# A change to a kernel

A Trainium2 kernel in raw Bass. Each change is traced through the code before it is run; then its result is given, and at the end why.

## The inputs

From the reference program:

~~~python
D_MODEL = 1024
BATCH = 1
SEQ = 2048
DEPTH = 1
CTX_LEN = 256
GRID_W = 64
EXPAND = 2
MIX_WIDTH = EXPAND * D_MODEL
HGRN_WIDTH = MIX_WIDTH // 2
FOURIER_WIDTH = MIX_WIDTH - HGRN_WIDTH
HGRN_HEAD_DIM = 128
HGRN_HEADS = HGRN_WIDTH // HGRN_HEAD_DIM
FOURIER_GROUPS = 4
FOURIER_GROUP_DIM = FOURIER_WIDTH // FOURIER_GROUPS
IN_WIDTH = 5 * HGRN_WIDTH + 2 * FOURIER_WIDTH
CHUNK = 32
POS_BASE = 10000.0
EPS = 1e-6
F_MIN = 1e-6
kernel_name = "hybrid_hgrn2_fnet_prefix"
F32 = jnp.float32
_drawn_inputs = setup_inputs
def setup_inputs(seed: int = 0) -> dict:
    key = jax.random.key(seed)
    ks = jax.random.split(key, 14)
    d = D_MODEL
    nrm = lambda k, s: jax.random.normal(k, s, dtype=F32)
    return {
        "x": nrm(ks[0], (BATCH, SEQ, d)),
        "c": nrm(ks[1], (BATCH, d)),
        "ctx": nrm(ks[2], (BATCH, CTX_LEN, d)),
        "c_ctx": nrm(ks[3], (d,)),
        "norm_w": 1.0 + 0.02 * nrm(ks[4], (DEPTH, d)),
        "w_ada": 0.5 * d ** -0.5 * nrm(ks[5], (DEPTH, d, 3 * d)),
        "b_ada": 0.01 * nrm(ks[6], (DEPTH, 3 * d)),
        "w_in": d ** -0.5 * nrm(ks[7], (DEPTH, d, IN_WIDTH)),
        "lower_bounds": 1.0 + 0.1 * nrm(ks[8], (2, DEPTH, HGRN_WIDTH)),
        "hgrn_norm_w": 1.0 + 0.02 * nrm(ks[9], (DEPTH, HGRN_WIDTH)),
        "w_fourier": FOURIER_GROUP_DIM ** -0.5 * nrm(ks[10], (DEPTH, FOURIER_GROUPS, FOURIER_GROUP_DIM, FOURIER_GROUP_DIM)),
        "b_fourier": 0.01 * nrm(ks[11], (DEPTH, FOURIER_WIDTH)),
        "w_out": MIX_WIDTH ** -0.5 * nrm(ks[12], (DEPTH, MIX_WIDTH, d)),
        "final_norm_w": 1.0 + 0.02 * nrm(ks[13], (d,)),
    }
def setup_inputs(seed=0):
    import zlib
    import numpy as np
    out = dict(_drawn_inputs(seed))
    spreads = {}
    factors = {'ctx': 51.148,
     'c_ctx': 64.0,
     'norm_w': 8.0,
     'b_ada': 8.0,
     'hgrn_norm_w': 27.864,
     'b_fourier': 51.017,
     'final_norm_w': 7.815}
    for name, (base, spread) in spreads.items():
        noise = np.random.default_rng([zlib.crc32(name.encode()), seed]).standard_normal(out[name].shape)
        drawn = base * np.exp(spread * noise) if base else spread * noise
        out[name] = __import__('jax').numpy.asarray(drawn.astype(out[name].dtype))
    for name, factor in factors.items():
        out[name] = (out[name] * factor).astype(out[name].dtype)
    return out
~~~

## The kernel

This version passes the check below. Parts that the changes do not touch are left out, as marked.

~~~python
from contextlib import ExitStack
from dataclasses import dataclass
import concourse.bass as bass
import numpy as np
from concourse import mybir
from concourse.alu_op_type import AluOpType as ALU
F32 = mybir.dt.float32
F32R = mybir.dt.float32r
U8 = mybir.dt.uint8
ACT = mybir.ActivationFunctionType
AX = mybir.AxisListType
P = 128
D = 1024
SEQ = 2048
CTX = 256
GRID_W = 64
KT = D // P
HEADS = 8
HG = HEADS * P
FG = 4
FC = 256
FW = FG * FC
MIX = HG + FW
NT = SEQ // P
GRP = 512
NG = SEQ // GRP
# ... lines 27 to 30 left out
DMA = 16
# ... lines 32 to 35 left out
def wait_count(engine, sem, n):
    if n > 0:
        engine.wait_ge(sem, n)
def row_on_all(ap_1d, n):
    return ap_1d.rearrange("(o n) -> o n", o=1).to_broadcast([P, n])
class Room:
    def __init__(self, nc, stage):
        self.nc, self.stage, self.stack, self.sems = nc, stage, ExitStack(), []
# ... lines 44 to 47 left out
    def clear(self, pool, but=()):
# ... lines 49 to 54 left out
    def at(self, name, shape, offset, dt=F32):
        return self.nc.alloc_sbuf_tensor_at(f"{self.stage}_{name}", shape, dt, offset=offset)
# ... lines 57 to 59 left out
    def ps(self, name, shape=(P, GRP), dt=F32):
        return self.stack.enter_context(self.nc.psum_tensor(f"{self.stage}_{name}", list(shape), dt))
    def sem(self, name):
        s = self.stack.enter_context(self.nc.semaphore(f"{self.stage}_{name}"))
        self.sems.append(s)
        return s
PIECES = {
# ... lines 67 to 74 left out
W = 256
H_GROUP = KT * GRP * 4
N_BLOCKS = HG // W
KB = 1024
WORK = 78 * KB
HALF_LINE = 64
@dataclass
class Handover:
# ... lines 83 to 87 left out
    s_out: object
    gate_row_done: object
    gate_added: object
    gate_out: object
    product: object
# ... lines 93 to 99 stand in the diff
    keys_stored: int
# ... lines 101 to 107 stand in the diff
    HC = KT * CTX * 4
    VALUE_BLOCK = (0, 1, 5, 14)
    BLOCK_V3, BLOCK_F, BLOCK_Q = 6, 12, 13
# ... lines 111 to 113 left out
    EVENS, ODDS = 3, 2
# ... lines 115 to 117 left out
    WAVE_FILL = len(FILLS)
    FIRST_FILL = WAVE_FILL + (EVENS + ODDS) * FG
    UNITS = 3 * NG
    LAST_FILL = FIRST_FILL + UNITS
# ... lines 122 to 147 left out
    state = r.at("state", [P, 2, P], work + 59392)
# ... lines 149 to 156 left out
    token_raw, token_lo = ([[r.at(f"{n}{o}{i}", [P, GRP], at + 2 * KB, dt) for i, at in enumerate(places)]
                            for o, places in enumerate((even_at, odd_at))] for n, dt in (("token_raw", F32), ("token_lo", F32R)))
    here = [r.at(f"here{i}", [P, GRP], spare + 2 * KB * i) for i in range(2)]
    both = [r.at(f"both{i}", [P, GRP], spare + (4 + 2 * i) * KB) for i in range(2)]
    there = r.at("there", [P, GRP + 1], spare + 8 * KB)
# ... lines 162 to 167 stand in the diff
    stage2 = [r.at(f"stage2{b}", [P, D], h_base + (NG + 3) * H_GROUP + 4096 * b) for b in range(4)]
    stage_c = [r.at(f"stage_c{b}", [P, D], hc_base + HC + 4096 * b) for b in range(CT)]
    row0 = [r.at(f"row0{b}", [P, H], h_base + 2048 * b) for b in range(4)]
# ... lines 171 to 186 left out
    cond_in, small_in, masks_in_sem, col_in = (r.sem(n) for n in ("cond_in", "small_in", "masks_in", "col_in"))
# ... lines 188 to 190 left out
    stored = [r.sem(f"stored{i}") for i in range(2)]
# ... lines 192 to 227 left out
    def _(pool):
        pool.memset(ident[:], 0.0).then_inc(cleared, 1)
# ... lines 230 to 233 left out
        for i in range(PAIRS):
            at, k = i // KT * GRP, i % KT
            pool.wait_ge(paired, i + 1)
            pool.dma_start(tokens[0][k * P:(k + 1) * P, at:at + GRP], both[i % 2][:]).then_inc(pair_stored[i % 2], DMA)
            pool.dma_start(tokens[1][k * P:(k + 1) * P, at:at + GRP], here[i % 2][:]).then_inc(pair_stored[i % 2], DMA)
        for i in range(2):
            pool.wait_ge(pair_stored[i], PAIRS * DMA)
        pool.wait_ge(mid_stored, EVENS * DMA)
        pool.dma_start(mid_rows[:], waves_mid[0:FG, :]).then_inc(mid_here, DMA)
        pool.dma_start(mid_low_rows[:], waves_mid[FG:2 * FG, :]).then_inc(mid_here, DMA)
        pool.wait_ge(mid_here, 2 * DMA)
        pool.tensor_tensor(mid_rows[:], mid_rows[:], mid_low_rows[:], ALU.add).then_inc(mid_folded, 1)
        pool.wait_ge(mid_folded, 1)
        pool.tensor_tensor(mid_half[:, 0:GRP], mid_rows[:, 0:GRP], mid_rows[:, HALF:GRP:-1], ALU.add)
        pool.tensor_copy(mid_half[:, GRP:GRP + 1], mid_rows[:, GRP:GRP + 1]).then_inc(mid_folded, 1)
        pool.wait_ge(mid_folded, 2)
        pool.tensor_tensor(mid_rows[:, 0:GRP], mid_rows[:, 0:GRP], mid_rows[:, HALF:GRP:-1], ALU.subtract).then_inc(mid_folded, 1)
        pool.wait_ge(mid_folded, 3)
# ... lines 252 to 257 stand in the diff
            if t >= NT:
                at = (t - NT) * P
# ... lines 260 to 268 left out
        def load_block(at, p):
            wait_count(sp, lo_done, p)
            sp.dma_start(raw[:], w_view[:, :, at:at + W]).then_inc(w_here, DMA)
# ... lines 272 to 275 left out
        def load_gate(j):
# ... lines 277 to 281 left out
            sp.dma_start(raw[:], ada_view[:, :, at:at + W]).then_inc(w_here, DMA)
# ... lines 283 to 756 left out
    def _(pe):
# ... lines 758 to 838 left out
        def wave_step(s):
            odd, j, k = step_of(s)
            size = ODD_N if odd else EVEN_N
            high, whole, low = slot(s)
# ... lines 843 to 846 left out
            for group in range(FG):
# ... lines 848 to 850 left out
                done = mm3(nc, bank[n_fill % 4][:, 0:size], w_high[k][:, group, :], w_low[k][:, group, :], high[:, 0:size], low[:, 0:size],
# ... lines 852 to 854 left out
            if not odd:
# ... lines 856 to 859 left out
                done = nc.tensor.matmul(ps_mid[0:FG, :], w_mid[:, k, 0:FG], low[:, 0:size], start=False, stop=k == KT - 1)
# ... lines 861 to 939 left out
        for f in range(KT):
            value_fill(NB - 1, f)
            if f == 1:
# ... lines 943 to 949 stand in the diff
MID = BASE // 2
LEVELS = (BASE, 16, 32, 64)
MASKED = 3
def score_masks():
    s, t = np.arange(P)[:, None], np.arange(P)[None, :]
    masks = np.zeros((P, 2, MASKED, P), np.uint8)
# ... lines 956 to 962 left out
class Leaving:
# ... lines 964 to 970 left out
    w_here: object
    all_products: int
# ... lines 973 to 979 stand in the diff
    PARTS = [slice(at, at + 32) for at in range(0, P, 32)]
    PIECE_SLOT = (0, 1, 0, 1, 0)
    PIECES_OF = [[(name, h + 1) for name in OF_NEXT] + [(name, h) for name in OF_THIS] for h in range(HEADS - 2)]
    PIECES_OF += [[(name, HEADS - 1) for name in OF_NEXT] + [("gate_f", HEADS - 2)],
                  [("gate_a", HEADS - 2)] + [(name, HEADS - 1) for name in OF_THIS]]
# ... lines 985 to 988 left out
    HC, VALUES, QUERY_W, RAW, GATE_W, OUT_ROWS, LITTLE = (work + i * KB for i in (60, 44, 28, 0, 8, 24, 76))
    row = 2 * KB
    def piece(n, offset):
        return r.at(n, [P, GRP], offset)
    def tiles(n, offset):
        return r.at(n, [P, TPG, P], offset)
# ... lines 995 to 998 left out
    query = [[piece(f"query{d}{b}", at + d * row) for b, at in enumerate((VALUES + 6 * row, RAW))] for d in range(2)]
    key = [[piece(f"key{d}{b}", at + d * row) for b, at in enumerate((HC + 6 * row, RAW + 2 * row))] for d in range(2)]
    value = [[tiles(f"value{d}{b}", at + d * row) for b, at in enumerate((VALUES, GATE_W + 4 * row))] for d in range(2)]
    gate = [piece(f"gate{d}", VALUES + (2 + d) * row) for d in range(2)]
    inverse = [piece(f"inverse{d}", VALUES + (4 + d) * row) for d in range(2)]
    first_half = [piece(f"first_half{d}", QUERY_W + (1 + d) * row) for d in range(2)]
# ... lines 1005 to 1011 stand in the diff
    ps = [[by_tile[6 + d], by_tile[d], by_tile[2 + d]] for d in range(2)]
    w_here = r.sem("w_here")
    hi_done, lo_done = r.sem("hi_done"), r.sem("lo_done")
    proj_done, proj_copied = r.sem("proj_done"), r.sem("proj_copied")
# ... lines 1016 to 1021 stand in the diff
    totalled = [r.sem(f"totalled{d}") for d in range(2)]
    copied = [r.sem(f"copied{d}") for d in range(2)]
# ... lines 1024 to 1035 left out
    def group_of(d, g):
        return g if d == 0 else NG - 1 - g
# ... lines 1038 to 1048 left out
        at = 2 * GRP // BASE - 2 * GRP // b
# ... lines 1050 to 1055 left out
    def _(pool):
# ... lines 1057 to 1060 left out
        pool.wait_ge(handed.product, handed.wave_fills)
        name, head = PIECES_OF[0][0]
        pool.dma_start(raw[:], w_view[:, :, bass.ds(PIECES[name][0] + head * P, P)]).then_inc(w_here, DMA)
        pool.wait_ge(handed.product, handed.first_fills)
        for d in range(2):
            pool.memset(first_half[d][:], 0.0).then_inc(near_cleared, 1)
# ... lines 1067 to 1073 stand in the diff
            if h == 2:
                for d in range(2):
                    pool.wait_ge(product[d], PROD * NG * h)
                    pool.wait_ge(o_stored[d], NG * h * DMA)
                front_room.clear(pool)
        turn(HEADS - 1)
    @block.sync
    def _(sp):
        def start_state(h):
            for d in range(2):
                wait_count(sp, chained[d], CHAIN * NG * h)
                sp.dma_start(state[d][:, TPG, :], states[d][bass.ds(h * P, P), :]).then_inc(start_here[d], DMA)
        def load(h, g, parts=("key", "value", "query")):
            for d in range(2):
                t = group_of(d, g) * GRP
                sem, b = loaded[d][g % 2], g % 2
                if "key" in parts:
                    sp.dma_start(key[d][b][:], scratch[key_names[d]][bass.ds(h * P, P), t:t + GRP]).then_inc(sem, DMA)
# ... lines 1092 to 1094 left out
                if "query" in parts:
                    sp.dma_start(query[d][b][:], scratch["query"][bass.ds(h * P, P), t:t + GRP]).then_inc(sem, DMA)
        def first_loads():
            for o_stage in range(2):
                sp.wait_ge(handed.stored[o_stage], handed.keys_stored)
# ... lines 1100 to 1134 left out
    def _(pe):
        def project_half(h, g, slot):
# ... lines 1137 to 1149 left out
            for k in range(half * KT // 2, (half + 1) * KT // 2):
                done = mm3(nc, ps_proj[unit % 2][:], hi[b][:, k, :], lo[b][:, k, :],
# ... lines 1152 to 1155 left out
        def tile(ap, t):
            return ap[:, t * P:(t + 1) * P]
        def step(h, g, last):
            n, b = NG * h + g, g % 2
            project_half(h, g, 0)
            for d in range(2):
                wait_count(pe, loaded[d][b], (2 * h + g // 2 + 1) * LOADS * DMA)
                wait_count(pe, operand[d], OPS * n + 1)
                for t in range(TPG):
                    for part in PARTS:
                        for half, keys in enumerate((first_half[d], key[d][b])):
                            done = nc.tensor.matmul(half_block(ps[d][0][part, t, part], d, half), tile(keys, t)[:, part],
# ... lines 1168 to 1173 left out
            for i in range(2):
                for d in range(2):
# ... lines 1176 to 1180 left out
                    for t in range(TPG):
                        for part in PARTS:
                            done = nc.tensor.matmul(meeting(ps[d][BANK_OF[i]][part, t, part], d, LEVELS[i]), tile(key[d][b], t)[:, part],
# ... lines 1184 to 1186 left out
            for i, size in ((2, 32), (3, 64)):
                for d in range(2):
                    wait_count(pe, operand[d], OPS * n + 2 + i)
                for t in range(TPG):
                    for pair in range(P // (2 * size)):
                        for d in range(2):
                            s, q = (2 * pair, 2 * pair + 1) if d == 0 else (2 * pair + 1, 2 * pair)
                            s, q = slice(s * size, (s + 1) * size), slice(q * size, (q + 1) * size)
                            done = nc.tensor.matmul(ps[d][2][s, t, q], tile(key[d][b], t)[:, s], tile(query[d][b], t)[:, q],
                                                    start=True, stop=True)
                            if t == TPG - 1 and pair == P // (2 * size) - 1:
                                done.then_inc(product[d], 1)
                project_half(h, g, 3 + i)
            project_half(h, g, 7)
            for d in range(2):
                wait_count(pe, operand[d], OPS * n + OPS)
                wait_count(pe, copied[d], MASKED * n + 1)
                for t in range(TPG):
                    done = nc.tensor.transpose(ps[d][0][:, t, :], tile(key[d][b], t), ident[:])
                done.then_inc(product[d], 1)
            project_half(h, g, 8)
            for d in range(2):
                wait_count(pe, key_t_copied[d], n + 1)
                wait_count(pe, copied[d], MASKED * n + 2)
                for t in range(TPG):
                    done = nc.tensor.matmul(ps[d][1][:, t, :], key_t[d][:, t, :], value[d][b][:, t, :], start=True, stop=True)
                done.then_inc(product[d], 1)
            project_half(h, g, 9)
            for d in range(2):
                wait_count(pe, copied[d], MASKED * n + MASKED)
# ... lines 1217 to 1226 stand in the diff
        pe.wait_ge(handed.s_copied, HEADS)
        for h in range(HEADS - 1):
# ... lines 1229 to 1233 left out
    def _(act):
# ... lines 1235 to 1259 left out
        def step(h, g, last):
# ... lines 1261 to 1269 left out
            for d in range(2):
                wait_count(act, product[d], PROD * n + OUT)
                wait_count(act, o_stored[d], n * DMA)
                if n == 0:
                    for sem in handed.stored:
                        act.wait_ge(sem, handed.all_stored)
                nc.scalar.activation(o[d][:], ps[d][2][:], ACT.Copy).then_inc(o_copied[d], 1)
# ... lines 1277 to 1288 left out
    def _(v):
# ... lines 1290 to 1293 left out
        def split_due(h, g, level):
            for j in range(len(PIECES_OF[h]) - 1):
                step, slot = [(i, slot) for i, slots in enumerate(SLOTS_OF[h]) for slot in slots][2 * NG * j + 2]
# ... lines 1297 to 1304 stand in the diff
        def prepare(h, g, part):
            n, b = NG * h + g, g % 2
            for d in range(2):
                if part == 0:
# ... lines 1309 to 1311 left out
                elif part == 1:
                    wait_count(v, gated[d], GATED * n + 1)
                    nc.vector.tensor_scalar(gate[d][:], key[d][b][:], -1.0, 1.0, ALU.mult, ALU.add).then_inc(gated[d], 1)
# ... lines 1315 to 1317 left out
                elif part < 3 + MID - 1:
# ... lines 1319 to 1322 left out
                    wait_count(v, gated[d], GATED * n + part)
# ... lines 1324 to 1328 left out
        def first_operands(h, g):
            n, b = NG * h + g, g % 2
            for d in range(2):
# ... lines 1332 to 1335 left out
                near = in_blocks(first_half[d][:], d)
                nc.vector.tensor_tensor(near[:, :, 0:MID - 1], ks[:, :, 0:MID - 1], f[:, :, 1:MID], ALU.mult)
                nc.vector.tensor_copy(near[:, :, MID - 1], ks[:, :, MID - 1])
                nc.vector.tensor_tensor(ks[:, :, 0:MID - 1], ks[:, :, 0:MID - 1], f[:, :, 1:MID], ALU.mult)
                nc.vector.tensor_tensor(ks[:, :, MID:BASE], ks[:, :, MID:BASE], inv[:, :, MID:BASE], ALU.mult).then_inc(operand[d], 1)
# ... lines 1341 to 1346 stand in the diff
                wait_count(v, operand[d], OPS * n + 1)
                nc.vector.tensor_tensor(qs, qs, f[:, :, 0:1].to_broadcast([P, GRP // BASE, BASE]), ALU.mult)
                nc.vector.tensor_tensor(ks, ks, f[:, :, BASE - 1:BASE].to_broadcast([P, GRP // BASE, BASE]), ALU.mult
                                        ).then_inc(operand[d], 1)
                wait_count(v, copied[d], MASKED * n)
                nc.vector.tensor_tensor(total_of(d, BASE), f[:, :, 0], f[:, :, BASE - 1], ALU.mult).then_inc(totalled[d], 1)
            if n == 0:
# ... lines 1354 to 1360 stand in the diff
                    tot = total_of(d, size).rearrange("p (n two o) -> p n two o", two=2, o=1)
                    shape = [P, GRP // (2 * size), size]
                    wait_count(v, product[d], PROD * n + 2 + i)
# ... lines 1364 to 1368 left out
                    wait_count(v, copied[d], MASKED * n + min(i + 1, MASKED - 1))
                    nc.vector.tensor_tensor(total_of(d, 2 * size), tot[:, :, 0, 0], tot[:, :, 1, 0],
# ... lines 1371 to 1377 stand in the diff
                if due is not None:
                    split_low(h, due)
# ... lines 1380 to 1386 stand in the diff
                    wait_count(v, start_here[d], (h + 1) * DMA)
                wait_count(v, product[d], PROD * n + 1)
                nc.vector.tensor_copy(state[d][:, 0, :], state[d][:, TPG, :]).then_inc(chained[d], 1)
            for j in range(TPG):
                for d in range(2):
                    t = j if d == 0 else TPG - 1 - j
                    wait_count(v, chained[d], CHAIN * n + j + 1)
                    if j == 0:
                        wait_count(v, product[d], PROD * n + INC)
                        wait_count(v, totalled[d], TOT * n + TOT)
                    nc.vector.scalar_tensor_tensor(state[d][:, j + 1, :], state[d][:, j, :], total_of(d, P)[:, j:j + 1],
                                                   ps[d][1][:, t, :], ALU.mult, ALU.add).then_inc(chained[d], 1)
# ... lines 1399 to 1408 left out
        v.wait_ge(handed.s_done, HEADS)
        for part in range(GATED + 1):
# ... lines 1411 to 1416 left out
    return Leaving(product=product, proj_done=proj_done, proj_copied=proj_copied, proj_stored=proj_stored, key_t_copied=key_t_copied,
                   o_copied=o_copied, o_stored=o_stored, w_here=w_here, all_products=PROD * NG * HEADS,
                   all_units=FIRST_UNIT[HEADS], units_of_head=FIRST_UNIT[1], steps=NG * HEADS)
HALF, QUART = SEQ // 2, SEQ // 4
TAIL_ROOM = 207 * KB + 256
SPARE = 12 * KB
MID_AT = 32
MID_K = 2 * MID_AT + FG
QT = QUART // P
def wave_tables():
# ... lines 1427 to 1437 left out
    last = np.zeros((FG, FC, FG))
    last[np.arange(FG), :, np.arange(FG)] = (-1.0) ** c / np.sqrt(SEQ * FC)
    by_row = lambda m: m.reshape(len(m), FC // P, P, -1).transpose(2, 0, 1, 3).reshape(P, -1)
    sign = (-1.0) ** np.arange(QUART)
    return (tab.reshape(-1, P, QUART).transpose(1, 0, 2).astype(np.float32),
# ... lines 1443 to 1449 stand in the diff
    F_FIRST = 6
    FOLD, SMALL_W, TAB = 0, 64 * KB + HALF_LINE, 80 * KB + 2 * HALF_LINE
    PARTS, ROWS, LITTLE = 144 * KB + 2 * HALF_LINE, 176 * KB + 3 * HALF_LINE, 204 * KB + 3 * HALF_LINE
    TAB_PLACE = (0, 2, 1, 3)
    def at(name, shape, offset, dt=F32):
        return r.at(name, shape, base + offset, dt)
    TIMES = (QT // 2, QT, QT // 2, QT)
    tab_hi = [at(f"tab_hi{a}", [P, TIMES[a], QUART], TAB + 16 * KB * TAB_PLACE[a], F32R) for a in range(4)]
    tab_raw, tab_lo = ([at(f"{n}{a}", [P, TIMES[a], QUART], TAB + 16 * KB * TAB_PLACE[a] + 8 * KB, dt) for a in range(4)]
                       for n, dt in (("tab_raw", F32), ("tab_lo", F32R)))
    u_slot = 4160
    u = [[at(f"u{i}{b}", [P, HALF + 1], FOLD + (2 * b + i) * u_slot) for b in range(2)] for i in range(2)]
# ... lines 1462 to 1469 stand in the diff
    w = at("w", [P, CC, FC], SMALL_W + 4 * KB)
    cw = at("cw", [P, FC], SMALL_W + 6 * KB)
    cw_hi, cw_lo = (at(n, [P, 2, FC], SMALL_W + HALF_LINE + (8 + 4 * i) * KB, F32R) for i, n in enumerate(("cw_hi", "cw_lo")))
    p_hi = [at(f"p_hi{a}", [P, QT, FC], PARTS + 4 * KB * a, F32R) for a in range(4)]
    p_lo = [at(f"p_lo{a}", [P, QT, FC], PARTS + 16 * KB + 4 * KB * a, F32R) for a in range(4)]
    sine = at("sine", [P, 2, QUART], ROWS)
    y = at("y", [P, SEQ], ROWS + 4 * KB)
    g = [at(f"g{c}", [P, SEQ], ROWS + (12 + 8 * c) * KB) for c in range(CC)]
    raw_sign_row, sign_row = at("raw_sign_row", [1, 2], LITTLE + 2 * KB + 288), at("sign_row", [1, 2], LITTLE + 2 * KB + 320, F32R)
    mid_hi, mid_lo = (at(n, [1, FC], LITTLE + i * KB, F32R) for i, n in enumerate(("mid_hi", "mid_lo")))
# ... lines 1480 to 1485 stand in the diff
    w_hi = [at(f"w_hi{k}", [P, D], w_slot(k), F32R) for k in range(2 * KT)]
    w_raw, w_lo = ([at(f"{n}{k}", [P, D], w_slot(k) + 4 * KB, dt) for k in range(2 * KT)] for n, dt in (("w_raw", F32), ("w_lo", F32R)))
# ... lines 1488 to 1496 left out
    res_gate, fnw, work, tmp = (at(n, [P, D], ROWS + (8 + 4 * i) * KB) for i, n in enumerate(("res_gate", "fnw", "work", "tmp")))
    row, col = (at(n, [P, H], ROWS + (24 + 2 * i) * KB) for i, n in enumerate(("row", "col")))
# ... lines 1499 to 1503 left out
    ps_p, ps_w = ([bank[i + j][:].rearrange("p (t n) -> p t n", t=2) for j in range(2)] for i in (4, 6))
    ps_mid_w = ps_w[1][0:FG, 1, :]
    ps_top = bank[4]
    ps_o = [bank[6:8], bank[4:6], bank[0:2]]
    ps_t = [bank[2 + i][:].rearrange("p (k n) -> p k n", n=P) for i in range(2)]
    def sems(*names):
# ... lines 1510 to 1516 stand in the diff
    half_done = r.sem("half_done")
    once_done, fold_done, fold_hi_done, fold_lo_done, set_once = sems("once_done", "fold_done", "fold_hi_done", "fold_lo_done", "set_once")
    table_hi_done, table_lo_done, signs_ready = sems("table_hi_done", "table_lo_done", "signs_ready")
    cw_done, cw_copied, cw_hi_done, cw_lo_done, mid_done, mid_hi_done, mid_lo_done = sems(
        "cw_done", "cw_copied", "cw_hi_done", "cw_lo_done", "mid_done", "mid_hi_done", "mid_lo_done")
    p_done, p_hi_done, p_lo_done = sems("p_done", "p_hi_done", "p_lo_done")
    y_done, sine_copied, combined, top_done, top_copied, y_gated = sems("y_done", "sine_copied", "combined", "top_done", "top_copied", "y_gated")
    w_here = [r.sem(f"w_here{k}") for k in range(2 * KT)]
    w_hi_done, w_lo_done = sems("w_hi_done", "w_lo_done")
    f_here = [r.sem(f"f_here{i}") for i in range(3)]
    f_hi_done, f_lo_done, f_used = sems("f_hi_done", "f_lo_done", "f_used")
    o_here, x_here, out_stored = ([r.sem(f"{n}{b}") for b in range(2)] for n in ("o_here", "x_here", "out_stored"))
    rows_here, hn_here, eps_set = sems("rows_here", "hn_here", "eps_set")
    summed, squared, reduced, rooted, inverted, scaled, gated, turned, a_hi_done, a_lo_done, a_used = sems(
        "summed", "squared", "reduced", "rooted", "inverted", "scaled", "gated", "turned", "a_hi_done", "a_lo_done", "a_used")
    coded, products_used, residual, row_squared, row_rooted, row_inverted, finished = sems(
# ... lines 1533 to 1541 left out
    EIGHTH = QUART // 2
# ... lines 1543 to 1579 left out
        r.clear(pool, but=LATE)
        heads_room.clear(pool, but=LATE)
    @block.sync
    def _(sp):
# ... lines 1584 to 1593 left out
        def load_g(n, c):
            at = n * FC + c * P
            sp.dma_start(g[c][:], gate_f[at:at + P, :]).then_inc(g_here[c], DMA)
        def store_y(n, c):
            at = n * FC + c * P
            sp.wait_ge(y_gated, 2 * n + c + 1)
            sp.dma_start(y_f[at:at + P, :], g[c][:]).then_inc(stored[c], DMA)
        def load_table(a):
            sp.dma_start(tab_raw[a][:], tables_in[:, TABLE_AT[a]:TABLE_AT[a] + TIMES[a]]).then_inc(table_here[a], DMA)
# ... lines 1603 to 1607 left out
        def load_o(t):
            tok, b = slice(t * P, (t + 1) * P), t % 2
            for d in range(2):
                sp.dma_start(o[d][b][:], o_rows[d][tok, :]).then_inc(o_here[b], DMA)
            sp.dma_start(ga[b][:], gate_a[:, tok].rearrange("(h p) t -> p h t", p=P)).then_inc(o_here[b], DMA)
        def load_x(t):
            tok, b = slice(t * P, (t + 1) * P), t % 2
            sp.dma_start(x[b][:], x_rows[tok, :]).then_inc(x_here[b], DMA)
            wait_count(sp, coded, t)
            sp.dma_start(row[:], row_codes[tok, :]).then_inc(x_here[b], DMA)
        sp.wait_ge(left.proj_done, left.all_units)
# ... lines 1619 to 1624 stand in the diff
        for d in range(2):
            sp.wait_ge(left.product[d], left.all_products)
        for dst, src in small:
            sp.dma_start(dst[:], src).then_inc(small_here, DMA)
# ... lines 1629 to 1633 left out
        for n in range(FG):
# ... lines 1635 to 1640 left out
            else:
                sp.wait_ge(p_done, 8 * FG)
                for c in range(CC):
                    sp.wait_ge(stored[c], (FG - 1) * DMA)
# ... lines 1645 to 1684 left out
    def _(v):
        def fold_again(n, a):
            src, op = u[a // 2][n % 2], (ALU.add, ALU.subtract, ALU.subtract, ALU.add)[a]
# ... lines 1688 to 1795 left out
        def add_codes(t):
# ... lines 1797 to 1799 left out
            nc.vector.tensor_tensor(x[b][:, H:D], x[b][:, H:D], col[:], ALU.add).then_inc(coded, 1)
        def add_residual(t):
# ... lines 1802 to 1810 left out
            nc.vector.tensor_tensor(x[b][:], x[b][:], tmp[:], ALU.add).then_inc(residual, 1)
        def finish(t):
            b = t % 2
            v.wait_ge(row_rooted, t + 1)
            nc.vector.reciprocal(fin[:, 2:3], fin[:, 1:2]).then_inc(row_inverted, 1)
# ... lines 1816 to 1821 stand in the diff
        v.wait_ge(set_once, 2)
        fold_again(0, 0)
# ... lines 1824 to 2054 left out
    def _(pe):
        def channel_weights(n):
# ... lines 2057 to 2060 left out
            for i in range(2):
                for half in (slice(0, P), slice(P, FC)):
                    for k in range(CC):
                        done = nc.tensor.matmul(ps_w[i][:, 0, half], chan[:, i, k, :], w[:, k, half],
                                                start=k == 0, stop=k == CC - 1)
                if i:
                    for half in (slice(0, P), slice(P, FC)):
                        for k in range(CC):
                            done = nc.tensor.matmul(ps_mid_w[:, half], chan_mid[:, n, k, :], w[:, k, half],
                                                    start=k == 0, stop=k == CC - 1)
# ... lines 2071 to 2080 stand in the diff
            for f in range(8):
                a = f // 2
                if f % 2 == 0:
                    pe.wait_ge(fold_lo_done, 4 * n + a + 1)
                wait_count(pe, p_lo_done, 8 * n + max(f - 1, 0))
                for t in range(2):
                    tile = f % 2 * 2 + t
                    at = slice(a * QUART + tile * P, a * QUART + (tile + 1) * P)
                    done = mm3(nc, ps_p[f % 2][:, t, :], fold_hi[:, at], fold_lo[:, at],
                               cw_hi[:, a // 2, :], cw_lo[:, a // 2, :], True, a >= 2)
                    if a < 2:
                        at = slice((1 - a) * QUART + tile * P, (1 - a) * QUART + (tile + 1) * P)
                        done = nc.tensor.matmul(ps_p[f % 2][:, t, :], mid_st[:, at], mid_w[:], start=False, stop=True)
                done.then_inc(p_done, 1)
        def waves(n, c):
# ... lines 2096 to 2100 left out
            for a in A_ORDER:
# ... lines 2102 to 2106 left out
                if a % 2:
                    for t in range(QT):
                        done = mm3(nc, ps_y[a][:], p_hi[a][:, t, ch], p_lo[a][:, t, ch], tab_hi[a][:, t, :], tab_lo[a][:, t, :],
                                   t == 0, t == QT - 1)
                else:
                    for i, out in enumerate((slice(0, EIGHTH), slice(EIGHTH, QUART))):
                        for t in range(QT // 2):
                            at = i * QT // 2 + t
                            done = mm3(nc, ps_y[a][:, out], p_hi[a][:, at, ch], p_lo[a][:, at, ch], tab_hi[a][:, t, out], tab_lo[a][:, t, out],
                                       t == 0, t == QT // 2 - 1 and (a, i) != (0, 0))
                        if a == i == 0:
                            nc.tensor.matmul(ps_y[0][:, out], mid_hi[0:1, ch], signs, start=False, stop=False)
                            done = nc.tensor.matmul(ps_y[0][:, out], mid_lo[0:1, ch], signs, start=False, stop=True)
# ... lines 2120 to 2196 left out
def program(nc, x, ctx, w_ada, b_ada, w_in, w_fourier, w_out, final_norm_w, conds, b_ada_cols, norm_w_cols, bounds_cols,
            hgrn_cols, b_fourier_cols, row_codes, col_code, masks_in, tables, chan_tables, sign_cols, sign_row, out):
    def scratch(name, shape):
        return nc.dram_tensor(name, shape, F32).ap()
# ... lines 2201 to 2206 stand in the diff
    pieces = {name: scratch(f"piece_{name}", (HG, SEQ)) for name in PIECES}
    y_f = scratch("fourier_out", (FW, SEQ))
    with Room(nc, "all") as r, Room(nc, "head") as heads_room:
        ident = r.sb("ident", [P, P])
        r.sb("lead", [P, HALF_LINE], U8)
        base = r.slab("room", TAIL_ROOM)
# ... lines 2213 to 2220 stand in the diff
            masks = s.at("masks", [P, 2, MASKED, P], work + WORK, U8)
            one_minus_lb = s.at("one_minus_lb", [P, 2, HEADS], work + WORK + 2 * MASKED * P)
            h_hi = [s.at(f"h_hi{g}", [P, KT, GRP], base + g * H_GROUP, F32R) for g in range(NG)]
            h_lo = [s.at(f"h_lo{g}", [P, KT, GRP], base + (NG + g) * H_GROUP, F32R) for g in range(NG)]
        with nc.Block() as block:
# ... lines 2226 to 2238 stand in the diff
            def _(pool):
                for sem in (*late, *pair_stored, mid_here):
# ... lines 2241 to 2276 left out
~~~

## The check

Each version is built for the chip and then run in the instruction-level simulator with its race detector on. The run must end, and the outputs must be finite and agree with the reference within bounds. A version can fail by a data race, a semaphore race, a deadlock, NaN or inf, wrong values, a read of memory that it has not written, or a refusal by the build. The simulator fills memory that was never written with NaN and refuses most reads of bytes that still belong to an earlier tile.

## Change 1, to the kernel above

~~~diff
--- before.py
+++ after.py
@@ -93,7 +93,7 @@
     evacuated: object
     stored: list
     masks_in: object
-    mid_ready: object
+    mid_here: object
     wave_fills: int
     first_fills: int
     all_fills: int
@@ -101,7 +101,7 @@
     queries_stored: int
     all_stored: int
 def front(nc, block, r, work, spare, bank, x_rows, ctx_rows, w_ada, w_in, conds, b_ada, b_ada_cols, norm_w_cols, bounds_cols, row_codes, col_code, masks_in,
-          ident, masks, one_minus_lb, h_base, h_hi, h_lo, states, value_rows, tokens, waves_even, waves_odd, waves_mid, mid_half, mid_st, pair_stored, mid_here, pieces, gate_row):
+          ident, masks, one_minus_lb, h_base, h_hi, h_lo, states, value_rows, tokens, waves_even, waves_odd, waves_mid, middle, middle_col, pair_stored, mid_here, pieces, gate_row):
     H = D // 2
     CT = CTX // P
     NB = N_BLOCKS
@@ -162,6 +162,8 @@
     mid_out = r.at("mid_out", [2 * FG, EVEN_N], spare + 10304)
     mid_rows = r.at("mid_rows", [FG, HALF + 2], spare)
     mid_low_rows = r.at("mid_low_rows", [FG, HALF + 2], spare + 4160)
+    mid_half = r.at("mid_half", [FG, QUART + 1], spare + 8320)
+    mid_st = r.at("mid_st", [MID_K, HALF], spare + 4160, F32R)
     gate_part = r.at("gate_part", [1, W], little + KB)
     w_mod = [r.at(f"w_mod{i}", [P, KT, GRP], h_base + at * H_GROUP) for i, at in enumerate((1, NG + 1, 2, NG + 2))]
     stage1 = [r.at(f"stage1{b}", [P, D], h_base + 3 * H_GROUP + 4096 * b) for b in range(4)]
@@ -252,6 +254,10 @@
         pool.tensor_tensor(mid_rows[:, GRP:GRP + W], mid_half[:, 0:W], mid_half[:, GRP:W:-1], ALU.add)
         pool.tensor_tensor(mid_rows[:, GRP + W:HALF], mid_half[:, 0:W], mid_half[:, GRP:W:-1], ALU.subtract)
         pool.memset(mid_st[:].bitcast(F32), 0.0).then_inc(mid_cleared, 1)
+        pool.wait_ge(mid_ready, 1)
+        pool.dma_start(middle[0:FG, :], mid_st[0:FG, :].bitcast(F32)).then_inc(mid_here, DMA)
+        pool.dma_start(middle[FG:2 * FG, :], mid_st[2 * MID_AT:2 * MID_AT + FG, :].bitcast(F32)).then_inc(mid_here, DMA)
+        pool.dma_start(middle_col, mid_half[:, W:W + 1]).then_inc(mid_here, DMA)
     @block.sync
     def _(sp):
         def load_x(t):
@@ -943,7 +949,7 @@
                 residual_gate(3)
     return Handover(z_done=z_done, sig_done=sig_done, key_t_copied=key_t_copied, s_done=s_done, s_copied=s_copied, s_out=s_out,
                     gate_row_done=gate_row_done, gate_added=gate_added, gate_out=gate_out, product=product, evacuated=evacuated,
-                    stored=stored, masks_in=masks_in_sem, mid_ready=mid_ready, wave_fills=FIRST_FILL, first_fills=LAST_FILL, all_fills=LAST_FILL + KT,
+                    stored=stored, masks_in=masks_in_sem, mid_here=mid_here, wave_fills=FIRST_FILL, first_fills=LAST_FILL, all_fills=LAST_FILL + KT,
                     keys_stored=(FIRST_STORE + 2 * NG) // 2 * DMA, queries_stored=(FIRST_STORE + UNITS) // 2 * DMA,
                     all_stored=(LAST_STORE + KT) // 2 * DMA)
 BASE = 8
@@ -973,7 +979,7 @@
     all_units: int
     units_of_head: int
     steps: int
-def heads(nc, block, r, front_room, work, bank, handed, w_in, one_minus_lb, ident, masks, h_hi, h_lo, states, value_rows, scratch, o_rows):
+def heads(nc, block, r, front_room, work, spare, bank, handed, w_in, one_minus_lb, ident, masks, h_hi, h_lo, states, value_rows, scratch, o_rows):
     PROD, OPS, GATED, CHAIN, TOT = 8, 6, 7, 5, 5
     KEYS_T, INC, OUT = 6, 7, 8
     BANK_OF = (1, 2, 2, 2)
@@ -1005,7 +1011,8 @@
     key_t = [tiles(f"key_t{d}", QUERY_W + (3 + d) * row) for d in range(2)]
     state = [r.at(f"state{d}", [P, TPG + 1, P], QUERY_W + 5 * row + d * (TPG + 1) * P * 4) for d in range(2)]
     total = [r.at(f"total{d}", [P, 2 * GRP // BASE], QUERY_W + 15 * KB + d * KB // 2) for d in range(2)]
-    score = [tiles(f"score{d}", at) for d, at in enumerate((GATE_W + 7 * row, LITTLE))]
+    near = [tiles(f"near{d}", at) for d, at in enumerate((GATE_W + 7 * row, LITTLE))]
+    score = [tiles(f"score{g}", spare + g * row) for g in range(NG)]
     o = [tiles(f"o{d}", OUT_ROWS + d * row) for d in range(2)]
     ps_proj = bank[4:6]
     by_tile = [b[:].rearrange("p (t n) -> p t n", n=P) for b in bank]
@@ -1016,6 +1023,8 @@
     proj_stored = [r.sem(f"proj_stored{b}") for b in range(2)]
     loaded = [[r.sem(f"loaded{d}{b}") for b in range(2)] for d in range(2)]
     near_cleared, score_cleared = r.sem("near_cleared"), r.sem("score_cleared")
+    group_cleared = [r.sem(f"group_cleared{d}") for d in range(2)]
+    joined = [r.sem(f"joined{d}") for d in range(2)]
     product = [r.sem(f"product{d}") for d in range(2)]
     operand = [r.sem(f"operand{d}") for d in range(2)]
     gated = [r.sem(f"gated{d}") for d in range(2)]
@@ -1067,7 +1076,7 @@
         pool.wait_ge(handed.product, handed.all_fills)
         pool.wait_ge(handed.gate_out, N_BLOCKS * DMA)
         for d in range(2):
-            pool.memset(score[d][:], 0.0).then_inc(score_cleared, 1)
+            pool.memset(near[d][:], 0.0).then_inc(score_cleared, 1)
         turn(0, first=1)
         for h in range(1, HEADS - 1):
             turn(h)
@@ -1217,10 +1226,10 @@
                 wait_count(pe, chained[d], CHAIN * n + TPG)
                 for t in range(TPG):
                     before = t if d == 0 else TPG - 1 - t
-                    nc.tensor.matmul(ps[d][2][:, t, :], score[d][:, t, :], value[d][b][:, t, :], start=True, stop=False)
-                    done = nc.tensor.matmul(ps[d][2][:, t, :], tile(query[d][b], t), state[d][:, before, :], start=False, stop=True)
+                    if g >= NG // 2:
+                        nc.tensor.matmul(ps[d][2][:, t, :], score[group_of(d, g)][:, t, :], value[d][b][:, t, :], start=True, stop=False)
+                    done = nc.tensor.matmul(ps[d][2][:, t, :], tile(query[d][b], t), state[d][:, before, :], start=g < NG // 2, stop=True)
                 done.then_inc(product[d], 1)
-        pe.wait_ge(handed.mid_ready, 1)
         pe.wait_ge(handed.sig_done, HEADS)
         pe.wait_ge(handed.gate_added, N_BLOCKS)
         pe.wait_ge(handed.key_t_copied, HEADS)
@@ -1297,8 +1306,21 @@
                 if (step, max(1, min(slot - 2, 4))) == (g, level):
                     return j + 1
             return None
-        def copy_scores(d, c, bank):
-            dst, mask, src = score[d][:], masks[:, d, c:c + 1, :], ps[d][bank][:]
+        def clear_scores(h, g):
+            n = NG * h + g
+            for d in range(2):
+                wait_count(v, product[1 - d], PROD * n)
+                nc.vector.memset(score[group_of(d, g)][:], 0.0).then_inc(group_cleared[d], 1)
+        def join_scores(h, g):
+            n = NG * h + g
+            for d in range(2):
+                whole = score[group_of(d, g)]
+                v.wait_ge(copied[d], MASKED * n + 1)
+                v.wait_ge(copied[1 - d], MASKED * (NG * h + NG - 1 - g) + MASKED)
+                nc.vector.tensor_tensor(whole[:], whole[:], near[d][:], ALU.add).then_inc(joined[d], 1)
+        def copy_scores(d, g, c, bank):
+            into = near[d] if c == 0 and g >= NG // 2 else score[group_of(d, g)]
+            dst, mask, src = into[:], masks[:, d, c:c + 1, :], ps[d][bank][:]
             if c == 1:
                 dst, mask, src = (meeting(ap, d, BASE) for ap in (dst, mask, src))
             nc.vector.copy_predicated(dst, mask.to_broadcast(list(dst.shape)), src).then_inc(copied[d], 1)
@@ -1341,6 +1363,10 @@
         def step(h, g, last):
             n, b = NG * h + g, g % 2
             ends = last and g == NG - 1
+            if g < NG // 2:
+                if n == 0:
+                    v.wait_ge(handed.mid_here, 5 * DMA)
+                clear_scores(h, g)
             for d in range(2):
                 qs, ks, f = (in_blocks(ap[:], d) for ap in (query[d][b], key[d][b], gate[d]))
                 wait_count(v, product[d], PROD * n + 1)
@@ -1354,7 +1380,13 @@
                 v.wait_ge(score_cleared, 2)
                 v.wait_ge(handed.masks_in, DMA)
             for d in range(2):
-                copy_scores(d, 0, 0)
+                if g < NG // 2:
+                    v.wait_ge(group_cleared[d], NG // 2 * h + g + 1)
+                else:
+                    wait_count(v, joined[d], NG // 2 * h + g - NG // 2)
+                copy_scores(d, g, 0, 0)
+            if g >= NG // 2:
+                join_scores(h, g)
             for i, size in enumerate(LEVELS):
                 for d in range(2):
                     qs, ks = ordered(query[d][b][:], d, size), ordered(key[d][b][:], d, size)
@@ -1371,7 +1403,9 @@
                                             ALU.mult).then_inc(totalled[d], 1)
                 if i == 0:
                     for d in range(2):
-                        copy_scores(d, 1, BANK_OF[0])
+                        if g >= NG // 2:
+                            v.wait_ge(joined[d], NG // 2 * h + g - NG // 2 + 1)
+                        copy_scores(d, g, 1, BANK_OF[0])
                 if not ends:
                     prepare(*next_step(h, g), 2 * i)
                 due = split_due(h, g, i + 1)
@@ -1380,7 +1414,7 @@
                 if not ends:
                     prepare(*next_step(h, g), 2 * i + 1)
             for d in range(2):
-                copy_scores(d, MASKED - 1, 2)
+                copy_scores(d, g, MASKED - 1, 2)
             for d in range(2):
                 wait_count(v, chained[d], CHAIN * n)
                 if g == 0:
@@ -1443,7 +1477,7 @@
             np.concatenate([by_row(chan), by_row(last)], axis=1).astype(np.float32),
             np.broadcast_to(sign.reshape(QT, P).T[:, :, None], (P, QT, 2)).astype(np.float32),
             sign[None, :].astype(np.float32))
-def tail(nc, block, r, heads_room, base, bank, left, ident, tables_in, chan_in, sign_cols_in, sign_row_in, w_fourier, b_cols_in, waves_even, waves_odd, mid_half, mid_st, gate_f, gate_a, y_f,
+def tail(nc, block, r, heads_room, base, bank, left, ident, tables_in, chan_in, sign_cols_in, sign_row_in, w_fourier, b_cols_in, waves_even, waves_odd, middle, middle_col, gate_f, gate_a, y_f,
          x_rows, row_codes, col_code, w_out, o_rows, gate_row, hgrn_cols_in, final_norm_w, out_rows):
     CC = FC // P
     H = D // 2
@@ -1462,8 +1496,9 @@
     halves = [at(f"halves{i}", [P, QUART + 1], FOLD + 4 * u_slot + 2112 * i) for i in range(2)]
     fold_hi, fold_lo = (at(n, [P, SEQ], FOLD + HALF_LINE + 33280 + 8 * KB * i, F32R) for i, n in enumerate(("fold_hi", "fold_lo")))
     fold = at("fold", [P, SEQ], FOLD + HALF_LINE + 33280 + 16 * KB)
-    mid_w = at("mid_w", [MID_K, FC], FOLD + HALF_LINE + 58880 + HALF_LINE, F32R)
-    mid_w_whole = at("mid_w_whole", [FG, FC], FOLD + HALF_LINE + 60 * KB)
+    mid_st = at("mid_st", [MID_K, HALF], FOLD + HALF_LINE + 33280 + 24 * KB, F32R)
+    mid_w = at("mid_w", [MID_K, FC], FOLD + 33280 + 28 * KB + 2 * HALF_LINE, F32R)
+    mid_w_whole = at("mid_w_whole", [FG, FC], FOLD + 33280 + 29 * KB + 2 * HALF_LINE)
     chan_all = at("chan", [P, 2 * CC * P + FG * CC * FG], SMALL_W)
     chan = chan_all[:, 0:2 * CC * P].rearrange("p (i k c) -> p i k c", i=2, k=CC)
     chan_mid = chan_all[:, 2 * CC * P:].rearrange("p (n k c) -> p n k c", n=FG, k=CC)
@@ -1480,6 +1515,7 @@
     sign_cols = at("sign_cols", [P, QT, 2], LITTLE + 2 * KB, F32R)
     raw_sign = at("raw_sign", [P, QT, 2], LITTLE + 2 * KB + 32)
     mid_in = at("mid_in", [P, 1], LITTLE + 2 * KB + 352)
+    mid_col = at("mid_col", [FG, 1], LITTLE + 2 * KB + 384)
     b_cols = at("b_cols", [P, FW // P], LITTLE + 2 * KB + 64)
     def w_slot(k):
         return FOLD + HALF_LINE + (k - KT) * 8 * KB if k >= KT else TAB + (2 * TAB_PLACE[k // 2] + k % 2) * 8 * KB
@@ -1510,7 +1546,7 @@
         return (r.sem(n) for n in names)
     chan_here, small_here = sems("chan_here", "small_here")
     u_here = [r.sem(f"u_here{b}") for b in range(2)]
-    mid_w_cleared = r.sem("mid_w_cleared")
+    mid_w_cleared, mid_cleared, mid_here = sems("mid_w_cleared", "mid_cleared", "mid_here")
     w_four_here = r.sem("w_four_here")
     table_here = [r.sem(f"table_here{a}") for a in range(4)]
     g_here, stored = ([r.sem(f"{n}{c}") for c in range(CC)] for n in ("g_here", "stored"))
@@ -1619,6 +1655,11 @@
         load_w(0)
         sp.dma_start(chan_all[:], chan_in).then_inc(chan_here, DMA)
         load_u(0)
+        sp.wait_ge(mid_cleared, 1)
+        for i in range(3):
+            part = middle[i // 2 * FG:(i // 2 + 1) * FG, :]
+            sp.dma_start(mid_st[i * MID_AT:i * MID_AT + FG, :].bitcast(F32), part).then_inc(mid_here, DMA)
+        sp.dma_start(mid_col[:], middle_col).then_inc(mid_here, DMA)
         load_table(0)
         load_table(2)
         load_table(1)
@@ -1816,6 +1857,7 @@
             v.wait_ge(row_inverted, t + 1)
             nc.vector.scalar_tensor_tensor(x[b][:], x[b][:], fin[:, 2:3], fnw[:], ALU.mult, ALU.mult).then_inc(finished, 1)
         v.wait_ge(left.proj_done, left.all_units)
+        nc.vector.memset(mid_st[:].bitcast(F32), 0.0).then_inc(mid_cleared, 1)
         for b in range(2):
             nc.vector.memset(u[1][b][:, HALF:HALF + 1], 0.0).then_inc(set_once, 1)
         nc.vector.memset(mid_w[:].bitcast(F32), 0.0).then_inc(mid_w_cleared, 1)
@@ -2071,10 +2113,11 @@
                 done.then_inc(cw_done, 1)
         def middle(n):
             pe.wait_ge(cw_copied, 2 * n + 2)
+            pe.wait_ge(mid_here, 4 * DMA)
             pe.wait_ge(cw_lo_done, 2 * n + 2)
             pe.wait_ge(fold_done, 5 * n + 1)
             nc.tensor.matmul(ps_w[0][0:1, 0, :], mid_in[:], cw[:], start=True, stop=False)
-            nc.tensor.matmul(ps_w[0][0:1, 0, :], mid_half[:, EIGHTH:EIGHTH + 1], mid_w_whole[:], start=False, stop=True).then_inc(mid_done, 1)
+            nc.tensor.matmul(ps_w[0][0:1, 0, :], mid_col[:], mid_w_whole[:], start=False, stop=True).then_inc(mid_done, 1)
         def channels(n):
             if n:
                 pe.wait_ge(top_copied, 2 * n)
@@ -2201,6 +2244,7 @@
     gate_row = scratch("residual_gate", (1, D))
     states = [scratch(f"context_state{d}", (HG, P)) for d in range(2)]
     value_rows = scratch("value_rows", (SEQ, HG))
+    middle, middle_col = scratch("middle", (2 * FG, HALF)), scratch("middle_col", (FG, 1))
     tokens = [scratch(f"token_{name}", (D, HALF)) for name in ("sums", "differences")]
     waves_even, waves_odd, waves_mid = scratch("waves_even", (FG * P, HALF + 2)), scratch("waves_odd", (FG * P, HALF)), scratch("waves_mid", (2 * FG, HALF + 2))
     o_rows = [scratch(f"head_out{d}", (SEQ, HG)) for d in range(2)]
@@ -2213,8 +2257,6 @@
         spare = r.slab("spare", SPARE)
         pair_stored = [r.sem(f"pair_stored{i}") for i in range(2)]
         mid_here = r.sem("mid_here")
-        mid_half = r.at("mid_half", [FG, QUART + 1], spare + 8320)
-        mid_st = r.at("mid_st", [MID_K, HALF], spare + 4160, F32R)
         bank = [r.ps(f"bank{i}") for i in range(8)]
         work = base + 128 * KB + 3 * HALF_LINE
         with Room(nc, "hidden") as s:
@@ -2226,13 +2268,13 @@
             with Room(nc, "front") as front_room:
                 handed = front(nc, block, front_room, work, spare, bank, x[0], ctx[0], w_ada, w_in, conds, b_ada, b_ada_cols, norm_w_cols,
                                bounds_cols, row_codes, col_code, masks_in, ident, masks, one_minus_lb, base, h_hi, h_lo, states,
-                               value_rows, tokens, waves_even, waves_odd, waves_mid, mid_half, mid_st, pair_stored,
+                               value_rows, tokens, waves_even, waves_odd, waves_mid, middle, middle_col, pair_stored,
                                mid_here, pieces, gate_row)
-                left = heads(nc, block, heads_room, front_room, work, bank, handed, w_in, one_minus_lb, ident, masks, h_hi, h_lo,
+                left = heads(nc, block, heads_room, front_room, work, spare, bank, handed, w_in, one_minus_lb, ident, masks, h_hi, h_lo,
                              states, value_rows, pieces, o_rows)
             with Room(nc, "tail") as tail_room:
                 late = tail(nc, block, tail_room, heads_room, base, bank, left, ident, tables, chan_tables, sign_cols, sign_row,
-                            w_fourier[0].rearrange("g c d -> (g c) d"), b_fourier_cols, waves_even, waves_odd, mid_half, mid_st,
+                            w_fourier[0].rearrange("g c d -> (g c) d"), b_fourier_cols, waves_even, waves_odd, middle, middle_col,
                             pieces["gate_f"], pieces["gate_a"], y_f, x[0], row_codes, col_code, w_out, o_rows, gate_row, hgrn_cols, final_norm_w, out[0])
         with nc.Block() as block:
             @block.gpsimd
~~~

### Trace

1. Hunks in order.
 - Handover: `mid_ready` becomes `mid_here`.
 - `front`: `mid_half` (spare+8320) and `mid_st` (spare+4160) become local; after `mid_ready` Pool stores `middle` twice and `middle_col` once, on `mid_here`.
 - `heads`: takes `spare`; the old `score[d]` becomes `near[d]`; `score[g]` sits at spare+2 KiB·g, g=0..3; new semaphores `group_cleared`, `joined`.
 - PE output: the score matmul runs only for g>=2; PE's wait on `mid_ready` goes.
 - Vector: `clear_scores`, `join_scores`, `copy_scores(d, g, ...)`.
 - `tail`: own `mid_st`, `mid_w` moved, `mid_col`, SP loads, `mid_cleared`, `mid_here`.
 - `program`: DRAM scratch, arguments.

2. Front stores. Pool earlier counts 2·16 on `mid_here` for `mid_rows` and `mid_low_rows`; three more DMAs give 80 = `5 * DMA`, which `v.wait_ge(handed.mid_here, 5 * DMA)` meets only when all five are complete. The first two were awaited by Pool with `2 * DMA` before the others were issued, so no partial mix. `mid_ready` is a front semaphore raised by a left-out writer of `mid_st`; the old PE wait in heads used the same value 1. Does `mid_ready` >= 1 also cover `mid_half[:, W]`? That column is written by Pool with `mid_folded` 2, awaited by Pool itself; the later writes fill `mid_rows`. It closes.

3. Does Pool's new wait hold up something? Pool's front program now ends with `pool.wait_ge(mid_ready, 1)`, and the heads Pool block follows on the same engine. `mid_ready` needs Vector or ACT work after `mid_cleared`, raised just above by Pool. In heads, Pool's next wait is on `handed.product`, from PE. PE's front work does not wait on heads Pool. The writer of `mid_ready` precedes Vector's end of front, so no cycle is visible.

4. Who else uses `spare` in heads? `score` fills spare 0..8191. Front uses it for `here`, `both`, `there`, `mid_out`, `mid_rows`, `mid_low_rows`, `mid_half`, `mid_st`, `w_mid`. The last readers are the writer of `mid_st` (reads `mid_rows`) and the stores. `mid_rows` at 0..4104, `mid_st` at 4160..8256, `mid_half` at 8320. Vector's first memset waits for the stores, which follow `mid_ready`, which follows reads of `mid_rows`. Does `n == 0` at g=0 cover both g=0 and g=1? It is in program order before both. Scores of groups 2 and 3 are cleared as d=1 targets. It closes.

5. Index walk. For d=0 at step g, the group is g; for d=1, it is 3-g. At g=0: clear `score[0]` (d0), `score[3]` (d1). g=1: `score[1]`, `score[2]`. At g=2: d0 targets `score[2]`, d1 `score[1]`; g=3: `score[3]`, `score[0]`. Each buffer thus collects one direction, then the other. For c=0 and g>=2 the full mask copy goes into `near[d]`, then is added; c=1 and c=2 copy with a predicate straight into the sum.

6. Does the copy with c=1 and c=2 overwrite the other direction's values? In scores laid [s, t], direction 0 keeps s<=t and direction 1 keeps s>=t; levels above the base block lie strictly in opposite triangles, so a predicated write lands on cells where the other direction wrote nothing. Only the within-base block, including the diagonal, may need addition, and c=0 uses the add. But c=1 covers `meeting(..., BASE)`, the off-block part, and c=0 covers the base blocks: with d0 upper and d1 lower they share the diagonal only. It closes, subject to left-out `score_masks` lines.

7. `near[d]` is cleared once by Pool (`score_cleared` 2) and each c=0 copy rewrites the same masked cells, so the unmasked cells stay zero. Reuse: g=2 first writes with `joined` wait at 2h+0; at h=0 that is none, then g=3 waits 1, and h=1, g=2 waits 2. `joined[d]` rises once per g>=2 step: two per head. Matching counts.
 At n=0 the wait `score_cleared` precedes the copies, before first use of `near` at g=2.

8. Counting `copied`: three per step per d: c=0, c=1, c=2. The join waits `copied[d]` >= 3n+1, the c=0 copy; and `copied[1-d]` >= 3(4h+3-g)+3. For g=2: step 1 of the head, its end; for g=3: step 0. Group of d0 at g=2 is 2, written by d1 at step 1. Right. All are issued earlier on Vector, so no hang.
 `operand`/`product` counts: `done.then_inc(product[d], 1)` still once per d, eight per step.

9. Clearing hazards: `clear_scores` at head h, g=0, d=0 clears `score[0]`, last read by PE's output for d=1 at head h-1, g=3: `product[1]` = PROD·4h. `wait_count(v, product[1 - d], PROD * n)` with n=4h covers it. d=1 clears `score[3]`, read by d=0 at g=3: `product[0]`. At g=1, d=0 clears `score[1]`, read by d=1 at previous g=2, n=4h+1 covers it. Also the join's write to `score[2]` at g=2 is cleared in the same head, ordered by `group_cleared` then copies then `copied`.
 Is the copy after clear ordered? `v.wait_ge(group_cleared[d], 2h+g+1)`: g=0 →1, g=1 →2, h=1 g=0 →3. Correct.

10. Does waiting on PROD·n at step n start hang? PE output of step n-1 waits on `chained` from Vector's end of step n-1 and on ACT's `o_copied`-style waits, if any, not on Vector step n. Does PE step n-1 output need `prepare` done? That is issued in step n-1. At the first wait, `product[1-d]` >= 8n is stronger than the existing first wait 8n+1, which follows directly. No cycle.

11. c=1 write against join: waits `joined` at 2h+g-2+1, right. For c=2 after c=1, the regions: for g<2 as before. PE reading `score` waits `copied[d]` >= 3n+3. Does that cover the other direction's content? Joined waited it, and joined precedes c=1's copy via the wait, which precedes c=2 on the queue. But c=2 is a predicated write to cells beyond c=1's.

12. Does completion of c=2 imply completion of the join and c=1 for PE? `copied` counts 3 increments; join was awaited by Vector before c=1. All covered.

13. The PE output arithmetic. For g<2 only `query @ state` with `start=True, stop=True`. For g>=2, the summed score times `value[d][b]`. Which group's values? At g=2, d=0, group 2, `value[0][0]`: group 2's. `score[2]` = d0 plus d1 intra-chunk scores. The total of both outputs is needed, and the tail adds `o[0]` and `o[1]` rows; each group gets its intra part once: groups 2, 3 through d0, groups 1, 0 through d1. Does the tail sum the two? `summed` is a semaphore there and `load_o` loads both onto `o[d][b]`; the summing line is left out.

14. Is the intra score common in scale? d0's and d1's scores use the same values and both are final decayed scores, so sharing is linear. The d=0 and d=1 `value` tiles hold the same value rows per token (`value_rows`). Fine.

15. PSUM bank hazards: at g<2 one matmul with start per tile slice into `ps[d][2]`; the slice formerly got two. Fresh `start=True` overwrites. PE waits on `copied` =3n+3 before writing the bank Vector reads: unchanged.

16. Tail. `mid_st` [68, 1024] F32R takes 4096 bytes at FOLD+64+33280+24·1024 = 57920, ending 62016. `fold` at 33344+16384=49728 ends 57920. `mid_w` at 33280+28672+128=62080, 1 KiB, ends 63104. `mid_w_whole` at 33280+29696+128=63104, ends 64128. SMALL_W = 65600. No overlap here. `mid_col` at LITTLE+2048+384, 4 bytes; `mid_in` at +352 is 4 bytes, `sign_row` at +320 is 8 bytes, no clash. LITTLE = 204 KiB+192; end = 206 KiB+580, below TAIL_ROOM 207 KiB+256.

17. `w_slot(k)` for k>=8: FOLD+64+(k-8)·8 KiB, k=15 at 57408..65600 overlaps `mid_st`, `mid_w` and `fold`. Is the late w load ordered after the last reader of `mid_st`, the channels matmul? It comes under Pool's `pool.wait_ge(p_done, 8 * FG)`, which counts every channels matmul. `mid_w` lay in the same slot earlier too, and the `mid_st` matmuls precede each `p_done` increment in PE order; the f=2,3 matmuls are covered.

18. What lived at base+57920..62016 in heads? It is within `h_hi`, base+g·16 KiB (g=3 from 49152). Vector's memset follows `v.wait_ge(left.proj_done, left.all_units)`, after which PE reads no more of h; `h_lo` is from 64 KiB on. SP's first loads use the same wait. Are Vector's own operations on h finished? They precede the projections. Closed.

19. SP loads: `middle[0:4]` for i=0,1 and `middle[4:8]` for i=2, into partitions 0-3, 32-35, 64-67; source rows stored from `mid_st[0:4]` and `[64:68]`. Row block 32 must equal block 0 in the original; the high/low pairing with `mid_w` of MID_K rows (high·high, high·low, low·high) makes that natural, though the writer is left out. F32R via bitcast bytes preserve rounding. `part` is 4 rows of 1024; shapes match `mid_st` HALF=1024. `mid_col` [4,1] from `middle_col` (4,1): legal.

20. DRAM ordering: SP reads `middle` after the stores? Stores complete before Vector's heads n=0 memset (`5 * DMA`), which precedes `mid_cleared` by Vector. `sp.wait_ge(mid_cleared, 1)` gives the order. `mid_here` of the tail reaches 64 = `4 * DMA`.

21. Does PE have F32R-written checks? The `mid_st` readers in channels come after `middle(n)`'s wait on `mid_here`? `middle` and `channels` order per n is left out; `channels(n)` reads `mid_st` from f=0, and its visible lines have no `mid_here` wait. In `channels(0)`, waits are `fold_lo_done` 1 and `p_lo_done`. If `middle(0)` were after `channels(0)`, this would race. Lines 2071-2080 show `middle` defined before `channels`, and its wait on `cw_lo_done, 2n+2` serves `channels`, which reads `cw_lo` with no wait of its own visible. That places `middle(n)` first.

22. Name check: inside `tail`, `middle` is now a parameter holding the DRAM AP, used in SP's block as `middle[i // 2 * FG:...]`. PE's block defines `def middle(n)` inside `_(pe)`, a local scope, so it shadows only there. In `front`, `middle` and Pool's closure are likewise by parameter; `mid_ready` is a front local. `near` in heads: `first_operands` assigns `near = in_blocks(...)` locally, which shadows only inside that function; `join_scores` and `copy_scores` read the outer list. Pool memset uses the outer list.

23. Semaphore clearing: `mid_here` from `program` is cleared at the end with `pair_stored`; it was an outer semaphore already, and Vector's wait is long past. `front_room.clear(pool)` runs at h==2: `mid_ready` is a front semaphore and its waiter is now Pool itself, earlier in program order. PE's removed wait cannot be missed. `mid_cleared` in front is a front semaphore too, raised by Pool before that wait. New heads semaphores are cleared by `heads_room.clear` at the end of the tail's Pool program.

24. Clearing order of `joined` and `group_cleared`: incremented and awaited on Vector only; the last `joined` at h=7, g=3 is awaited before c=1's copy, and the last output follows. Tail `mid_cleared` is awaited by SP, `mid_here` by PE, all before final stores; the LATE set is left out.

25. Operand legality. Join: [128,4,128] fp32, three SBUF operands from partition 0. Pool's DMA of `mid_st[64:68]` is plain, same dtype by bitcast. `middle_col` source `mid_half[:, W:W+1]` has a one-element last dimension. QUART+1 = 513 columns, W=256 = EIGHTH: the same column. The mid matmul reads `mid_col[:]` [4,1] against `mid_w_whole` [4,256]: legal shapes.

26. Weighing. The riskiest new access is Vector's memset over `spare`, closed by `v.wait_ge(handed.mid_here, 5 * DMA)`; next is the reuse of each score buffer, closed by `wait_count(v, product[1 - d], PROD * n)`. Left-out parts that bear are the mask contents, the tail's sum of both directions, and the tail's call order. Nothing printed leads to a failure, so the forecast is a pass.

Verdict before the run: it passes the check (chance of passing: 77 in 100).

### Result

The version passed the check. It also gave the right result on a Trainium2 chip.

## Why change 1 passed

A near version failed with a data race:

~~~text
RaceCondition: Single-core race (core 0)
WRITE(head_score0_5677) without proper synchronization with prior op READ(head_score0_5677) which is PE instruction #4409, but this WRITE is only synchronized with PE instructions through #4408.
Prior Instruction I-7504 :  PE Matmult wait:S[head_chained1]>=19 out=[dt.float32@all_bank3_set:[[512, 128], [1, 128]]] in=[dt.float32@head_value11_5662_set:[[512, 128], [1, 128]], dt.float32@head_score0_5677_set:[[512, 128], [1, 128]]] start_tensor_calc=True stop_tensor_calc=False tile_size=(128, 128) tile_position=(0, 0) 
[cut]
~~~

From that version to this one:

~~~diff
--- before.py
+++ after.py
@@ -1310,5 +1310,5 @@
             n = NG * h + g
             for d in range(2):
-                wait_count(v, product[d], PROD * n)
+                wait_count(v, product[1 - d], PROD * n)
                 nc.vector.memset(score[group_of(d, g)][:], 0.0).then_inc(group_cleared[d], 1)
         def join_scores(h, g):
~~~

The riskiest place is the reuse of the four `score` buffers across heads. `group_of(d, g)` is `g` for d=0 and `NG - 1 - g` for d=1, so at g=0 of a new head d=0 clears `score[0]`. That buffer's last reader is the other direction, d=1, at g=3 of the head before.

`wait_count(v, product[1 - d], PROD * n)` keeps it right. With n=4 it asks `product[1]` for 32, which arrives only with d=1's last output matmul of step 3.

The near version asked `product[d]`, here `product[0]`. Its 32 comes from d=0's last output matmul, and the PE loop issues d=1's output matmuls after that one. The message fits: the unprotected read waits `head_chained1` >= 19, which is `CHAIN * n + TPG` = 5·3+4, so n=3 and d=1. It reads `head_score0` with `value11` into bank3, which is `by_tile[2 + d]`. It is PE instruction #4409, while the write is ordered only through #4408, likely d=0's last output matmul. The write is the `memset` of `score[0]`.

The rule, from the message and the code, is that a write must be ordered after the last reader, here in the other direction.

The trace in hindsight. The forecast was right. Step 9 decided it: it named d=1 at g=3 of the previous head as the reader of `score[0]` and closed it with `product[1 - d]`.

One step is false. Step 10 says "`product[1-d]` >= 8n is stronger than the existing first wait 8n+1". 8n is the lower count, so the new wait is the weaker one; that still supports finding no cycle.

Steps 6, 13, 17, 19 and 21 rested on left-out lines: masks, the sum of both directions, the late weight load, the writer of `mid_st`, and the order of `middle(n)` and `channels(n)`. The simulator run and the right result on the chip settle these for this version.

To carry over. When two directions that walk the groups in opposite order come to share one buffer per group, find which direction reads each buffer last, and make the next clear wait on that direction's semaphore.
